# A change to a kernel

A Trainium2 kernel in raw Bass. Each change is traced through the code before it is run; then its result is given, and at the end why.

## The inputs

From the reference program:

~~~python
D_MODEL = 1024
BATCH = 1
SEQ = 256
DEPTH = 1
MLA_HEADS = 8
MLA_Q_RANK = 384
MLA_KV_RANK = 256
MLA_NOPE = 64
MLA_ROPE = 32
MLA_V = 64
MLA_SCALE = 1.0 / math.sqrt(MLA_NOPE + MLA_ROPE)
ROPE_THETA = 10000.0
FOX_HEADS = 8
FOX_DIM = 64
FOX_SCALE = 1.0 / math.sqrt(FOX_DIM)
D_FF = 2816
CONV_WIDTH = 3
BLOCK_Q = 128
EPS = 1e-6
N_ADA = 6
IN_SPLITS = (
    MLA_Q_RANK,
    MLA_KV_RANK,
    MLA_ROPE,
    FOX_HEADS * FOX_DIM,
    FOX_HEADS * FOX_DIM,
    FOX_HEADS * FOX_DIM,
    FOX_HEADS,
    D_MODEL,
    D_MODEL,
)
D_IN = sum(IN_SPLITS)
IN_OFFSETS = tuple(int(v) for v in np.cumsum(IN_SPLITS)[:-1])
D_MIX = D_MODEL
D_CONV = D_MIX // 2
D_ATTN = D_MIX - D_CONV
CONV_GROUPS = 8
HEAD_DIM = 64
V_DIM = 2 * HEAD_DIM
N_HEADS = D_ATTN // V_DIM
Q_WIDTH = N_HEADS * 2 * HEAD_DIM
D_IN_2 = 3 * D_CONV + 2 * Q_WIDTH + N_HEADS * V_DIM
Q_BLOCK = 128
N_EXPERT_GROUPS = 4
EXPERTS_PER_GROUP = 8
TOP_K = 2
D_EXPERT = D_MODEL // 2
_drawn_inputs = setup_inputs
def setup_inputs(seed=0):
    out = dict(first_inputs(seed))
    for name, value in second_inputs(seed + 1).items():
        if name != "x":
            out[name + "_2"] = value
    return out
def setup_inputs(seed=0):
    import zlib
    import numpy as np
    out = dict(_drawn_inputs(seed))
    spreads = {}
    factors = {'q_norm_g': 3.365,
     'kv_norm_g': 2.671,
     'conv_b': 3.641,
     'q_norm_g_2': 2.728,
     'k_norm_g_2': 3.502,
     'lambda_k2_2': 3.998,
     'conv_out_g_2': 11.115,
     'attn_subln_g_2': 12.358,
     'ffn_norm_g_2': 5.17}
    for name, (base, spread) in spreads.items():
        noise = np.random.default_rng([zlib.crc32(name.encode()), seed]).standard_normal(out[name].shape)
        drawn = base * np.exp(spread * noise) if base else spread * noise
        out[name] = __import__('jax').numpy.asarray(drawn.astype(out[name].dtype))
    for name, factor in factors.items():
        out[name] = (out[name] * factor).astype(out[name].dtype)
    return out
~~~

## The kernel

This version passes the check below. Parts that the changes do not touch are left out, as marked.

~~~python
import math
from contextlib import ExitStack
import numpy as np
import concourse.bass as bass
from concourse import mybir
F32 = mybir.dt.float32
F32R = mybir.dt.float32r
I32 = mybir.dt.int32
ALU = mybir.AluOpType
ACT = mybir.ActivationFunctionType
AX_X = mybir.AxisListType.X
P = 128
SEQ = 256
TT = SEQ // P
D = 1024
# ... lines 16 to 32 left out
GROUPS, EPG, D_EXP = 4, 8, 512
EXPERTS = GROUPS * EPG
CAP = 64
PER_IT = 4
UP_A = 6
TURNS = EXPERTS // PER_IT
LG = GROUPS + EXPERTS
PAIRS = EXPERTS // 2
UNIT = 8 * D_EXP
FIRST_BANKS = (3, 1, 6, 7)
# ... lines 43 to 48 stand in the diff
RING1 = 3
CHUNK = 2 * 512
CHUNKS = 4
EARLY, TAIL = 7, 8
ROW = {}
_at = 0
for _name, _n in (("b_ada", 48), ("mix_g", 8), ("q_g", 3), ("kv_g", 2), ("ffn_g", 8), ("fin_g", 8),
                  ("attn_g2", 8), ("conv_w2", 12), ("conv_out_g2", 4), ("subln", 1), ("ffn_g2", 8),
# ... lines 57 to 68 left out
def dense_items():
# ... lines 70 to 83 left out
    o = np.cumsum([0, Q_RANK, KV_RANK + ROPE, 512, 512, 520, 512, 512, 512, 512]).tolist()
    win = {nm: (o[i], o[i + 1] - o[i]) for i, nm in enumerate(["cq", "ckv", "fq", "fk", "fv", "g0", "g1", "g2", "g3"])}
    def in_item(nm, acc):
        c0, n = win[nm]
# ... lines 88 to 93 left out
    for nm, c0, n, k0, kn, slot in (("scale0", D, D, 0, 4, None), ("scale1", D, D, 4, 4, None), ("shift0", 0, 512, 0, 8, 4)):
# ... lines 95 to 137 left out
    loaded, last = [0] * 9, {}
    for it in items:
        loaded[it["slot"]] += 16
        it["loaded"] = loaded[it["slot"]]
        it["before"] = last.get(it["slot"])
        last[it["slot"]] = it
# ... lines 144 to 151 left out
def two_pi_parts():
# ... lines 153 to 158 left out
    return parts + [float(np.float32(rest))]
def build(nc, t, out):
    ctx = ExitStack()
    sems = {}
    def S(name):
        if name not in sems:
            sems[name] = ctx.enter_context(nc.semaphore(name))
        return sems[name]
    def sb(name, shape, dt=F32):
        return ctx.enter_context(nc.sbuf_tensor(name, shape, dt))
    with ctx:
        ps = ctx.enter_context(nc.psum_tensor("ps", [P, 8, 512], F32))
# ... lines 171 to 174 left out
        with nc.sbuf_tensor("wl", [P, CHUNKS, CHUNK], F32R) as wl:
            pass
        slot6 = sb("slot6", [P, SLOT])
        with nc.sbuf_tensor("wh", [P, CHUNKS, CHUNK], F32R) as wh:
# ... lines 179 to 181 left out
        with nc.sbuf_tensor("hL", [P, KD, SEQ], F32R) as hL, nc.sbuf_tensor("hH", [P, KD, SEQ], F32R) as hH:
            pass
        slot7 = sb("slot7", [P, 2 * KD * SEQ])
        with nc.sbuf_tensor("under_y0", [P, 8 * SEQ], F32), nc.sbuf_tensor("y_tok0", [P, D], F32) as y_tok0:
            pass
        aH = sb("aH", [P, 12, SEQ], F32R)
        with nc.sbuf_tensor("under_y1", [P, 8 * SEQ], F32), nc.sbuf_tensor("y_tok1", [P, D], F32) as y_tok1:
            pass
        aL = sb("aL", [P, 12, SEQ], F32R)
        xT = sb("xT", [P, KD, SEQ])
        with nc.sbuf_tensor("eH", [P, D], F32R) as eH, nc.sbuf_tensor("eL", [P, D], F32R) as eL, \
                nc.sbuf_tensor("pick1", [P, TT, 2 * P], F32R) as pick1, nc.sbuf_tensor("pick0", [P, TT, 2 * P], F32R) as pick0:
# ... lines 194 to 202 stand in the diff
        scale_m = sb("scale_m", [P, KD])
        scale_f = sb("scale_f", [P, KD])
        scale_2 = sb("scale_2", [P, KD])
        gain_sq = sb("gain_sq", [P, KD, 2])
        r12 = sb("r12", [P, TT])
        r12_sq = sb("r12_sq", [P, TT])
        eps_r = sb("eps_r", [P, TT])
        ssq_o = sb("ssq_o", [P, N_HEADS2, TT])
        ident = sb("ident", [P, P])
# ... lines 212 to 229 left out
        nFT = sb("nFT", [64 + HEADS, SEQ])
# ... lines 231 to 238 left out
        ada_row = wc[:, 3 * P:3 * P + 512]
        c_rep = y_tok0
        n_sq = wb[:, 0:KD * SEQ].rearrange("p (k n) -> p k n", k=KD)
        n_t = wb[:, KD * SEQ:2 * KD * SEQ].rearrange("p (k n) -> p k n", k=KD)
        n_row = wc[:, 1152:1152 + SEQ]
        CKQ = Q_RANK + KV_RANK + ROPE
        cqkv = wc[:, 0:TT * CKQ].rearrange("p (t n) -> p t n", t=TT)
# ... lines 246 to 251 left out
        rope_tmp = wc[:, 1408:1920].rearrange("p (i n) -> p i n", i=2)
# ... lines 253 to 255 left out
        prob = wc[:, 0:1152].rearrange("p (b n) -> p b n", b=3)
        pT = wc[:, 1152:1920].rearrange("p (b n) -> p b n", b=2)
        r12_sq_b = wc[:, 1408:1408 + SEQ]
# ... lines 259 to 278 left out
        squares_junk = wa[:, 1408:1408 + SEQ].rearrange("p (t n) -> p t n", t=TT)
# ... lines 280 to 282 left out
        def rt(*shape):
            n = int(np.prod(shape))
# ... lines 285 to 303 left out
        sel = eH[:, 0:TT * EXPERTS].rearrange("p (t g e) -> p t g e", t=TT, g=GROUPS)
        tri_r, ones_r = eL[:, 640:640 + P], eL[:, 640 + P:640 + 2 * P]
        later = sb("later", [P, EPG, EPG])
        comb = sb("comb", [P, TT, PAIRS, 3])
# ... lines 308 to 318 left out
        sg = wc[:, 0:512]
        eact = wc[:, 512:1024]
        eactT = wc[:, 1024:1536].rearrange("p (k n) -> p k n", k=4)
# ... lines 322 to 338 left out
        def unit(u):
            i = u % UNITS
            if i in (1, 2):
                return work[:, UNIT * (i - 1):UNIT * i]
            if i in UNIT_RING:
                return ring[:, IT[UNIT_RING[i]]["slot"], 0:UNIT]
            return {0: early[:], 4: slot7[:], 6: wb[:, 0:UNIT], 8: slot3[:, 0:UNIT], 9: slot6[:, 0:UNIT]}[i]
        def unit_loaded(u, passes):
            i = u % UNITS
            if i == 0:
                name = f"slot{EARLY}_loaded"
            elif i in (1, 2):
                name = f"slot{3 + i}_loaded"
            elif i in UNIT_RING:
                name = f"slot{IT[UNIT_RING[i]]['slot']}_loaded"
            else:
                return S(f"unit{i}_loaded"), passes * (16 * unit_loads[i]) + 16 * (u // UNITS + 1)
            return S(name), passes * (16 * unit_loads[i]) + (base_loaded[int(name[4])] + 16 * (u // UNITS + 1))
        unit_loads = [len(range(i, PER_PASS, UNITS)) for i in range(UNITS)]
# ... lines 358 to 360 left out
        def _(sp):
            sp.dma_start(colT[:], W["cols"]).then_inc(S("cols_loaded"), 16)
            def load_unit(u):
                if u < PER_PASS - 1:
                    sp.dma_start(unit(u), W["experts"][u]).then_inc(unit_loaded(u, 0)[0], 16)
                else:
                    half = UNIT // 2
                    sp.dma_start(unit(u)[:, 0:half], W["experts"][u][:, 0:half]).then_inc(unit_loaded(u, 0)[0], 16)
                    sp.dma_start(unit(u)[:, half:UNIT], W["experts"][u][:, half:UNIT]).then_inc(S("quarter_loaded"), 16)
            for it in items:
# ... lines 371 to 373 left out
                elif before:
# ... lines 375 to 398 left out
            def rest_of_pass(used):
                for u in range(UNITS, PER_PASS):
                    sp.wait_ge(S("unit_used"), used + (u - UNITS + 1))
# ... lines 402 to 405 left out
            with sp.If(n > 1):
                with sp.Fori(1, n) as p:
                    used = p * PER_PASS
                    sp.wait_ge(S("unit_used"), used)
# ... lines 410 to 412 left out
            for i in range(6):
                tt, cs = i % 2, (slice(0, 512), slice(512, 768), slice(768, 1024))[i // 2]
                sp.wait_ge(S("y_sum"), n * Y_PASS + max(i - 1, 0))
# ... lines 416 to 418 left out
        def _(pool):
# ... lines 420 to 462 left out
            for i in range(2):
                pool.wait_ge(S("xc_out"), i + 1)
                nc.gpsimd.tensor_tensor(cz[:, 2 * i:2 * i + 2, :], cz[:, 2 * i:2 * i + 2, :],
                                        r12_sq_b.unsqueeze(1).to_broadcast([P, 2, SEQ]), ALU.mult).then_inc(S("xc_scaled"), 1)
# ... lines 467 to 473 left out
        def _(act):
# ... lines 475 to 479 left out
            def split(name, a=0, b=None):
                it = IT[name]
                for ci in range(a, len(it["chunks"]) if b is None else b):
# ... lines 483 to 488 left out
                    nc.scalar.activation(wh[:, c % CHUNKS, 0:n], src, ACT.Copy).then_inc(S("chunk_high"), 1)
# ... lines 490 to 516 left out
            nc.scalar.activation(c_rep[:], ps[:, 2:4, :].rearrange("p a b -> p (a b)"), ACT.Copy).then_inc(S("c_steps"), 1)
# ... lines 518 to 534 left out
            for i in range(2):
                nc.scalar.activation(fqT[:, 2 * i:2 * i + 2, :].rearrange("p a b -> p (a b)"), ps[:, IT["fq"]["acc"] + i, :],
                                     ACT.Copy, scale=FOX_SCALE).then_inc(S("fq_out"), 1)
# ... lines 538 to 540 left out
            for i in range(2):
                nc.scalar.activation(fkT[:, 2 * i:2 * i + 2, :].rearrange("p a b -> p (a b)"), ps[:, IT["fk"]["acc"] + i, :],
                                     ACT.Copy).then_inc(S("fk_out"), 1)
# ... lines 544 to 557 left out
            def uq_out(i):
                for tt in range(TT):
                    nc.scalar.activation(q_tok[:, tt, 4 * i:4 * i + 4, :].rearrange("p h n -> p (h n)"),
                                         ps[:, IT[f"uq{i}"]["acc"] + tt, 0:384], ACT.Copy).then_inc(S("uq_out"), 1)
            def ukv_out(i):
                for tt in range(TT):
# ... lines 564 to 566 left out
                    nc.scalar.activation(v_tok[:, tt, 256 * i:256 * i + 256].rearrange("p (h n) -> p h n", h=4),
                                         kv[:, :, NOPE:NOPE + VDIM], ACT.Copy).then_inc(S("ukv_out"), 1)
# ... lines 569 to 578 left out
            def gate_out(j):
                done(f"g{j}")
                for i in range(2):
                    nc.scalar.activation(sig[:, 4 * j + 2 * i:4 * j + 2 * i + 2, :].rearrange("p a b -> p (a b)"),
                                         ps[:, IT[f"g{j}"]["acc"] + i, :], ACT.Copy).then_inc(S("gate_out"), 1)
            split("g1", 0, 2)
            gate_out(0)
            for i in range(4):
                act.wait_ge(S("k_turned"), i + 1)
                nc.scalar.activation(kT[0:QK, 2 * i:2 * i + 2, :].rearrange("p a b -> p (a b)"), ps[0:QK, 6 + i % 2, :],
                                     ACT.Copy).then_inc(S("kT_out"), 1)
# ... lines 590 to 595 left out
            def turn_out(a):
# ... lines 597 to 599 left out
                nc.scalar.activation(pT[:, a % 2, :], ps[:, 4, 0:3 * P], ACT.Copy).then_inc(S("att_pT"), 1)
            def o_high(j):
                act.wait_ge(S("att_pv"), 2 * j + 2)
                nc.scalar.activation(aH[:, (j + 4) % 8, :], ps[:, 5 + j % 2, 0:SEQ], ACT.Copy).then_inc(S("o_high"), 1)
# ... lines 604 to 626 left out
            for m in range(KD):
# ... lines 628 to 630 left out
                nc.scalar.activation(hH[:, m, :], yF[:, m, :], ACT.Copy).then_inc(S("y_high"), 1)
# ... lines 632 to 654 left out
            def ff_high(j):
# ... lines 656 to 659 left out
                nc.scalar.activation(aH[:, k:k + 2, :], actF[:, j % 2], ACT.Copy).then_inc(S("ff_high"), 1)
# ... lines 661 to 681 left out
            for k in range(KD):
                act.wait_ge(S("xT_ready"), XT_BASE[2] + k + 1)
                nc.scalar.activation(hH[:, k, :], xT[:, k, :], ACT.Copy, scale=scale_2[:, k:k + 1]).then_inc(S("norm_high"), 1)
# ... lines 685 to 689 left out
            nc.scalar.activation(r12_sq_b, ps[:, 5, 0:SEQ], ACT.Copy).then_inc(S("r12_out"), 1)
# ... lines 691 to 699 left out
            for tt in range(TT):
                nc.scalar.activation(v2[:, tt, :], ps[:, IT["v2"]["acc"] + tt, :], ACT.Copy, scale=r12[:, tt:tt + 1])\
# ... lines 702 to 707 left out
            for i in range(2):
                act.wait_ge(S("k2_turned"), i + 1)
                nc.scalar.activation(kT2[:, 2 * i:2 * i + 2, :].rearrange("p a b -> p (a b)"), ps[:, 6 + i, :], ACT.Copy,
                                     scale=colT[:, ROW["kg2"]:ROW["kg2"] + 1]).then_inc(S("kT2_out"), 1)
            done("xc")
            for i in range(2):
                nc.scalar.activation(cz[:, 2 * i:2 * i + 2, :].rearrange("p a b -> p (a b)"), ps[:, IT["xc"]["acc"] + i, :],
                                     ACT.Copy).then_inc(S("xc_out"), 1)
            split("cg", 3)
            N2 = 2 * N_HEADS2
            def turn_out2(h):
# ... lines 719 to 723 left out
                nc.scalar.activation(pT[:, h % 2, :], ps[:, 4, 0:3 * P], ACT.Copy).then_inc(S("diff_pT"), 1)
# ... lines 725 to 733 left out
            def o2_out(h):
                act.wait_ge(S("sub_n"), h + 1)
                for tt in range(TT):
                    ins = nc.scalar.activation(o2[:, tt, h * V2:h * V2 + V2], ps[:, 6 + h % 2, tt * P:tt * P + P], ACT.Copy,
                                               scale=r_o[:, h, tt:tt + 1])
                ins.then_inc(S("o2_out"), 1)
            def high_o2(h):
                act.wait_ge(S("o2_turned"), h + 1)
                nc.scalar.activation(aH[:, 4 + h, :], ps[:, 5 - h % 2, 0:SEQ], ACT.Copy, scale=sub8[:, 0:1])\
# ... lines 743 to 754 left out
            for m in range(4):
                nc.scalar.activation(cy[:, m, :], cz[:, m, :], ACT.Copy, scale=colT[:, w2c + 8 + m:w2c + 9 + m])\
# ... lines 757 to 782 left out
            for m in range(4):
                act.wait_ge(S("mixF"), m + 1)
                nc.scalar.activation(aH[:, m, :], cy[:, m, :], ACT.Copy).then_inc(S("mix_high"), 1)
            split("w2o_conv", 2)
            for i in range(4):
                hf, tt = divmod(i, 2)
                cs = slice(512 * hf, 512 * hf + 512)
                act.wait_ge(S("res_turned"), i + 1)
                nc.scalar.activation(hnH[:, tt, cs], ps[:, 4 + 2 * tt + hf, :], ACT.Copy).then_inc(S("hn_high"), 1)
                nc.scalar.activation(y_tok[tt][:, cs], ps[:, 4 + 2 * tt + hf, :], ACT.Copy).then_inc(S("y_sum"), 1)
            act.wait_ge(S("y_sum"), 4)
            for tt in range(TT):
                if tt:
                    act.wait_ge(S("row_sq"), 1)
                nc.scalar.activation(wc[:, 0:D], y_tok[tt][:], ACT.Square, accum_out=ssq[:, tt:tt + 1]).then_inc(S("row_sq"), 1)
            def gather_out(turn, i, bank):
                act.wait_ge(S("gathered"), turn * 4 + (i + 1))
                for kk in range(2):
                    g2 = ROW["ffn_g2"] + 2 * i + kk
                    ins = nc.scalar.activation(xg[:, 2 * i + kk, :], ps[:, bank, SEQ * kk:SEQ * kk + SEQ], ACT.Copy,
                                               scale=colT[:, g2:g2 + 1])
                ins.then_inc(S("xg_out"), 1)
            def weight_out(pair):
                act.wait_ge(S("pick_turned"), pair + 1)
                for j in range(2):
                    r = slice(64 * j, 64 * j + 64)
                    nc.scalar.activation(w_slot[r, 0:1], ps[r, 5, 256 + j:257 + j], ACT.Copy)
                ins = nc.scalar.activation(w_slot[:, 1:2], ps[:, 5, 258:259], ACT.Copy)
                ins.then_inc(S("w_out"), 1)
            act.wait_ge(S("npass_ready"), 1)
            n = act.value_load(npass[0:1, 0:1], min_val=1, max_val=SEQ // CAP)
            with act.Fori(0, n) as p:
                for i in range(4):
                    gather_out(p * TURNS, i, FIRST_BANKS[i])
                act.wait_ge(S("g_shift"), 1)
                act.wait_ge(S("norm_rstd"), 5)
                for tt in range(TT):
                    ins = nc.scalar.activation(gexp[:, tt, :], gtmp[:, tt, :], ACT.Exp, scale=rstd[:, tt:tt + 1])
                ins.then_inc(S("g_exp"), 1)
                act.wait_ge(S("e_shift"), 1)
                for tt in range(TT):
                    ins = nc.scalar.activation(ed_e[:, tt:tt + 1], ed[:, tt:tt + 1], ACT.Exp, scale=rstd[:, tt:tt + 1])
# ... lines 825 to 859 stand in the diff
        def _(pe):
            def mm(o_, l, r, start, stop):
                return nc.tensor.matmul(o_, l, r, start=start, stop=stop, skip_group_check=True)
            def chunk(name, ci, xh, xl, by_token, banks=None, first=True, last=True, ready=None, between=None):
                it = IT[name]
                n = it["n"]
                b0 = it["acc"] if banks is None else banks
# ... lines 867 to 869 left out
                for kk in range(kn):
# ... lines 871 to 875 left out
                    st, sp_ = first and k == 0, last and k == it["kn"] - 1
                    h = wh[:, c % CHUNKS, kk * n:(kk + 1) * n]
                    l = wl[:, c % CHUNKS, kk * n:(kk + 1) * n]
                    if by_token:
                        for tt in range(TT):
                            ts = slice(tt * P, tt * P + P)
# ... lines 882 to 885 left out
                    else:
                        for m in range(n // P):
                            cs = slice(m * P, m * P + P)
# ... lines 889 to 893 left out
            def linear(name, xh, xl, by_token, banks=None, first=True, last=True, ready=None):
                for ci in range(len(IT[name]["chunks"])):
                    chunk(name, ci, xh, xl, by_token, banks, first, last, ready)
# ... lines 897 to 917 left out
            def turn_cols(i, c0, n):
                pe.wait_ge(S("ada_row"), i)
                for c in range(c0, c0 + n, P):
                    ins = nc.tensor.transpose(ps[:, 6, c:c + P], ada_row[:, c:c + P], ident[:])
                ins.then_inc(S("ada_turned"), 1)
            def ada_turn(n):
                pe.wait_ge(S("ada_row"), n)
                for s in range(4):
                    ins = nc.tensor.transpose(ps[:, 6, s * P:s * P + P], ada_row[:, s * P:s * P + P], ident[:])
                ins.then_inc(S("ada_turned"), 1)
            def norm_totals(n, bank, k0=0, k1=KD):
                rows_n = 2 if n == 2 else 1
                for k in range(k0, k1):
                    pe.wait_ge(S("norm_sq"), SQ_BASE[n] + k + 1)
                    for tt in range(TT):
                        ins = mm(ps[:, bank, rows_n * tt:rows_n * tt + rows_n], n_sq[:, k, tt * P:tt * P + P],
# ... lines 934 to 936 left out
            def norm_spread(ready, count, src, bank, c0=0):
                pe.wait_ge(S(ready), count)
                for tt in range(TT):
                    ins = mm(ps[:, bank, c0 + tt * P:c0 + tt * P + P], src[:, tt:tt + 1].to_broadcast([P, P]), ident[:],
# ... lines 941 to 944 left out
            for k in range(KD):
                ins = mm(ps[:, 2 + k // 4, P * (k % 4):P * (k % 4) + P], cact[:, k:k + 1].to_broadcast([P, P]), ident[:],
# ... lines 947 to 953 left out
            def keep_warm(n):
                for _ in range(n):
                    mm(ps[:, IT["cq"]["acc"], 0:P], ones, ident[:], True, True)
# ... lines 957 to 977 left out
            for j in range(5):
                for tt in range(TT):
                    src = cqkv[:, tt, j * P:j * P + P]
                    ins = nc.tensor.transpose(ps[:, 4 + j // 2, 256 * (j % 2) + P * tt:256 * (j % 2) + P * tt + P], src, ident[:])
# ... lines 982 to 1007 left out
            for i in range(4):
                for src, bank, sem, free in ((q_tok, 4, "q_turned", "qT_out"), (k_tok, 6, "k_turned", "kT_out")):
                    if i >= 2:
                        pe.wait_ge(S(free), i - 1)
                    for hh in range(2):
                        for tt in range(TT):
                            c0 = 256 * hh + P * tt
                            ins = nc.tensor.transpose(ps[0:QK, bank + i % 2, c0:c0 + P], src[:, tt, 2 * i + hh, :], ident[:])
                    ins.then_inc(S(sem), 1)
            def fox_scores(a):
                if a >= 2:
                    pe.wait_ge(S("att_in"), a)
                for tt, (c0, n) in enumerate(((0, P), (P, 2 * P))):
                    for i in range(2):
                        r = slice(64 * i, 64 * i + 64)
                        mm(ps[:, 2 + i, c0:c0 + n], fqT[r, a // 2, tt * P:tt * P + P], fkT[r, a // 2, 0:n], tt == 0, False)
                    for i in range(2):
                        r = slice(64 * i, 64 * i + HEADS)
                        ins = mm(ps[:, 2 + i, c0:c0 + n], ident[r, 64 * i + a + i:64 * i + a + i + 1].to_broadcast([HEADS, P]),
# ... lines 1027 to 1038 left out
            def turn(a):
# ... lines 1040 to 1042 left out
                for i, c0 in enumerate((0, P, 2 * P)):
                    ins = nc.tensor.transpose(ps[:, 4, i * P:i * P + P], prob_of(a)[:, c0:c0 + P], ident[:])
                ins.then_inc(S("att_turned"), 1)
            def values(a):
# ... lines 1047 to 1052 left out
                for i in range(2):
                    mm(ps[64 * i:64 * i + 64, 5 + j % 2, 0:SEQ], v[:, 0, 64 * (h + i):64 * (h + i) + 64], pT[:, i, 0:SEQ], True, False)
# ... lines 1055 to 1155 left out
            def turn_in(src, bank, sem):
                for i in range(2):
                    for hh in range(2):
                        for tt in range(TT):
                            h = 2 * i + hh
                            ins = nc.tensor.transpose(ps[:, bank + i, 256 * hh + P * tt:256 * hh + P * tt + P],
                                                      src[:, tt, h * P:h * P + P], ident[:])
# ... lines 1163 to 1175 left out
            def scores2(h):
                if h:
                    pe.wait_ge(S("att_in"), N1 + 2 * h)
                for tt, (c0, n) in enumerate(((0, P), (P, 2 * P))):
                    for c in range(2):
                        r = slice(64 * c, 64 * c + 64)
# ... lines 1182 to 1184 left out
            def turn2(h):
# ... lines 1186 to 1188 left out
                for i, c0 in enumerate((0, P, 2 * P)):
                    ins = nc.tensor.transpose(ps[:, 4, i * P:i * P + P], prob_of(N1 + 2 * h)[:, c0:c0 + P], ident[:])
                ins.then_inc(S("diff_turned"), 1)
            def turn_o2(h):
# ... lines 1193 to 1195 left out
                for tt in range(TT):
                    ins = nc.tensor.transpose(ps[:, 5 - h % 2, P * tt:P * tt + P], o2[:, tt, h * P:h * P + P], ident[:])
                ins.then_inc(S("o2_turned"), 1)
            def values2(h):
# ... lines 1200 to 1202 left out
                vs = slice(h * V2, h * V2 + V2)
# ... lines 1204 to 1239 left out
            for m in (4, 5, 6, 7, 0, 1, 2, 3):
                if m == 0:
                    pe.wait_ge(S("cy_ready"), 2)
                cs = slice(m * P, m * P + P)
# ... lines 1244 to 1261 left out
            for m in range(4):
                for tt in range(TT):
                    for g in range(2):
                        c0 = 8 * tt + 2 * m + g
                        ins = mm(ps[64 * g:64 * g + 64, 6 + m // 2, 256 * (m % 2) + P * tt:256 * (m % 2) + P * tt + P],
                                 rstd[:, c0:c0 + 1].to_broadcast([P, 64]), ident[:], tt == 0 and m % 2 == 0, True)
# ... lines 1268 to 1276 left out
            def turn_res(i):
                hf, tt = divmod(i, 2)
                for j in range(4):
                    ins = nc.tensor.transpose(ps[:, 4 + 2 * tt + hf, j * P:j * P + P],
                                              xT[:, 4 * hf + j, tt * P:tt * P + P], ident[:])
# ... lines 1282 to 1288 left out
            for m in range(KD):
                cs = slice(m * P, m * P + P)
# ... lines 1291 to 1311 left out
            def gather(parity, i, bank):
                pick = pick_in[parity]
                for kk in range(2):
                    k = 2 * i + kk
                    o_ = ps[:, bank, 256 * kk:256 * kk + 256]
                    for tt in range(TT):
                        mm(o_, hnH[:, tt, k * P:k * P + P], pick[:, tt, :], kk == 0 and tt == 0, False)
                        ins = mm(o_, hnL[:, tt, k * P:k * P + P], pick[:, tt, :], False, tt == TT - 1)
                ins.then_inc(S("gathered"), 1)
            def slots_of(parity, r, pair):
                pick = pick_in[parity].bitcast(F32)
                for tt in range(TT):
                    mm(ps[:, 5, 256:259], pick[:, tt, P * r:P * r + P], comb[:, tt, pair, :], tt == 0, tt == TT - 1)
                for tt in range(TT):
                    ins = nc.tensor.transpose(ps[:, 5, P * tt:P * tt + P], pick[:, tt, P * r:P * r + P], ident[:])
# ... lines 1327 to 1333 stand in the diff
                        k = 4 * half + kk
                        if part == 0 and q % 2 == 0 and k % 2 == 0:
                            pe.wait_ge(S("xg_out"), p * (4 * TURNS) + (2 * q + k // 2 + 1))
                        for j in range(2):
                            c0 = 64 * (2 * (q % 2) + j)
# ... lines 1339 to 1347 stand in the diff
                pe.wait_ge(S("pick_half"), p * (2 * TURNS) + 2)
                for i in range(4):
                    if i % 2 == 0:
                        pe.wait_ge(S("hn_low"), i + 2)
                    gather(0, i, FIRST_BANKS[i])
# ... lines 1353 to 1411 stand in the diff
                    else:
                        pe.wait_ge(S("quarter_loaded"), p * 16 + 16)
# ... lines 1414 to 1432 stand in the diff
            chain = [0]
            V = nc.vector
            def link(ins):
                chain[0] += 1
                ins.then_inc(S("dve_chain"), 1)
                dve.wait_ge(S("dve_chain"), chain[0])
            def split(name, a=0, b=None):
# ... lines 1440 to 1450 left out
            def norm_mean(n, count, bank):
                rows_n = 2 if n == 2 else 1
                dve.wait_ge(S("norm_sum"), count)
                cols = ps[:, bank, 0:rows_n * TT].rearrange("p (t r) -> p r t", t=TT)
# ... lines 1455 to 1491 left out
            for part in two_pi_parts():
                link(V.scalar_tensor_tensor(out=trig[:, 2], in0=trig[:, 1], scalar=-part, in1=cur, op0=ALU.mult, op1=ALU.add))
                cur = trig[:, 2]
            pi_lo = float(np.nextafter(np.float32(math.pi), np.float32(0)))
# ... lines 1496 to 1539 left out
            def scaled(k0, k1):
                for k in range(k0, k1):
                    V.scalar_tensor_tensor(out=n_t[:, k, :], in0=xT[:, k, :], scalar=scale_m[:, k:k + 1], in1=ps[:, 4, 0:SEQ],
# ... lines 1543 to 1832 left out
            for k in range(KD):
                V.scalar_tensor_tensor(out=xT[:, k, :], in0=xT[:, k, :], scalar=colT[:, ROW["fin_g"] + k:ROW["fin_g"] + k + 1],
                                       in1=ps[:, 7, 0:SEQ], op0=ALU.mult, op1=ALU.mult).then_inc(S("xT_ready"), 1)
# ... lines 1836 to 1893 left out
            def taps(tap):
                for m in range(4):
                    dve.wait_ge(S("cy_1"), m + 1)
                    v = cy[:, m, tap:SEQ]
                    col = w2c + 4 * (2 - tap) + m
                    ins = V.scalar_tensor_tensor(out=v, in0=cz[:, m, 0:SEQ - tap], scalar=colT[:, col:col + 1], in1=v,
# ... lines 1900 to 1965 left out
            V.tensor_copy(eL[:, 640:640 + 2 * P], tri_ones[:]).then_inc(S("mixF"), 1)
            for m in range(KD):
                if m == KD - 2:
                    done("w2o_conv")
                elif m % 2 == 0:
# ... lines 1971 to 1973 left out
            def low_tokens(i):
                hf, tt = divmod(i, 2)
                cs = slice(512 * hf, 512 * hf + 512)
                dve.wait_ge(S("hn_high"), i + 1)
                dve.wait_ge(S("y_sum"), i + 1)
# ... lines 1979 to 2013 left out
            def pick_tokens(e0, parity):
                for tt in range(TT):
                    V.tensor_tensor(pick_in[parity][:, tt, :].rearrange("p (e s) -> p e s", e=PER_IT),
                                    slot_no[:].unsqueeze(1).to_broadcast([P, PER_IT, CAP]),
                                    posm[:, tt, e0:e0 + PER_IT].unsqueeze(2).to_broadcast([P, PER_IT, CAP]), ALU.is_equal)\
                        .then_inc(S("pick_half"), 1)
# ... lines 2020 to 2031 left out
            for tt in range(TT):
                V.tensor_copy(comb[:, tt, :, 2], rstd[:, tt:tt + 1].to_broadcast([P, PAIRS]))
# ... lines 2034 to 2051 left out
            dve.wait_ge(S("y_sum"), 4)
            dve.wait_ge(S("npass_ready"), 1)
            n = dve.value_load(npass[0:1, 0:1], min_val=1, max_val=SEQ // CAP)
            with dve.Fori(0, n) as p:
                def add_put(at, tt, c0, n, bank):
                    v = y_tok[tt][:, c0:c0 + n]
                    dve.wait_ge(S("e_put"), p * Y_PASS + (at + 1))
                    dve.wait_ge(S("y_sum"), p * Y_PASS + (at + 1))
                    V.tensor_tensor(v, v, ps[:, bank, 0:n], ALU.add).then_inc(S("y_sum"), 1)
                def low_out(at, c0, n, bank):
# ... lines 2062 to 2092 stand in the diff
def kernel(**inputs):
    import concourse.bacc as bacc
    from concourse.bass_utils import run_bass_kernel_spmd
    nc = bacc.Bacc("TRN2", target_bir_lowering=False, num_devices=1, dynamic_dma_scratch_size=1024)
    given = {k: np.asarray(v) for k, v in inputs.items()}
    def flat(name):
        if name == "w_ada_T":
            return given["w_ada"].reshape(given["w_ada"].shape[-2:]).T
        return given[name].reshape(given[name].shape[-2:])
    def by_row(a, width=P):
        return np.ascontiguousarray(a).reshape(-1, width)
    lam_rows = np.zeros((4, P), np.float32)
    for j, name in enumerate(("lambda_q1_2", "lambda_k1_2", "lambda_q2_2", "lambda_k2_2")):
        lam_rows[j, 0:HEAD2] = given[name].reshape(-1)
    rows = [by_row(given[name]) for name in ("b_ada", "norm_mix_g", "q_norm_g", "kv_norm_g", "norm_ffn_g", "norm_final_g",
                                             "attn_norm_g_2", "conv_w_2", "conv_out_g_2", "attn_subln_g_2", "ffn_norm_g_2")]
    rows += [by_row(np.tile(given[name].reshape(-1), 2)) for name in ("q_norm_g_2", "k_norm_g_2")]
    rows += [lam_rows, by_row(given["conv_w"]), by_row(given["conv_b"]), by_row(given["c"])]
    router = np.concatenate([flat("w_router_group_2"), flat("w_router_expert_2")], axis=1).reshape(KD, P, LG)
    cols = np.concatenate([np.concatenate(rows, axis=0).T, np.tile(given["b_forget"].reshape(1, HEADS), (P, 1)),
                           np.ascontiguousarray(given["positions"].reshape(TT, P).T.astype(np.int32)).view(np.float32),
                           router.transpose(1, 0, 2).reshape(P, KD * LG)], axis=1)
    items, _, _, total = dense_items()
    dense = np.empty(total, np.float32)
    for it in items:
        w = np.concatenate([flat(name)[P * k0:P * (k0 + it["kn"]), c0:c0 + n].reshape(it["kn"], P, n)
                            for name, k0, c0, n in it["srcs"]], axis=2)
# ... lines 2120 to 2132 stand in the diff
    build(nc, t, out)
    nc.finalize()
    res = run_bass_kernel_spmd(nc, [feeds], core_ids=[0])
    return res.results[0]["out"].reshape(1, SEQ, D)
~~~

## The check

Each version is built for the chip and then run in the instruction-level simulator with its race detector on. The run must end, and the outputs must be finite and agree with the reference within bounds. A version can fail by a data race, a semaphore race, a deadlock, NaN or inf, wrong values, a read of memory that it has not written, or a refusal by the build. The simulator fills memory that was never written with NaN and refuses most reads of bytes that still belong to an earlier tile. The race detector takes semaphore waits and drains, with what follows from them, as order. Queue order serves between TensorE's matmuls and transposes, except in the row-tile case below; on another engine it does not order a compute instruction's write after an earlier compute instruction's read, whatever the distance. It also counts as data races, when nothing orders them, two engines on one PSUM bank and 32-partition quadrant, reads included; two matmuls from different row tiles of one tiling mode into one bank and quadrant; and two Pool instructions in which different Q7 cores both read or both write the same 16 partitions, the cores being counted from each operand's start partition. A wait on an engine's compute instruction covers its earlier compute instructions. Most reads of SBUF or PSUM bytes last written under another tensor's name are refused, padding included.

## Change 1, to the kernel above

~~~diff
--- before.py
+++ after.py
@@ -43,6 +43,8 @@
 UNITS = 10
 PER_PAIR = 6
 PER_PASS = PER_PAIR * PAIRS
+GATE_AT = [max(PER_PAIR * q - 2, 0) for q in range(PAIRS)]
+DOWN_AT = [GATE_AT[q + 1] + 4 for q in range(PAIRS - 1)] + [PER_PASS - 2]
 Y_PASS = 4 * PAIRS + 2
 E_PASS = 2 * PAIRS + 1
 SLOT = 8 * 512
@@ -194,9 +196,9 @@
             pass
         wa = sb("wa", [P, 3072])
         wb = sb("wb", [P, 4096])
-        with nc.sbuf_tensor("under_pickT", [P, 1536], F32), nc.sbuf_tensor("pickT", [P, SEQ], F32R) as pickT:
+        with nc.sbuf_tensor("under_pickT", [P, 1536], F32), nc.sbuf_tensor("pickT", [P, 2, SEQ], F32R) as pickT:
             pass
-        wc = sb("wc", [P, 1920])
+        wc = sb("wc", [P, 2048])
         colT = sb("colT", [P, N_COLS])
         adaT = sb("adaT", [P, 6 * KD])
         cact = sb("cact", [P, KD])
@@ -825,35 +827,35 @@
                 ins.then_inc(S("e_exp"), 1)
                 for q in range(PAIRS):
                     pair, next_turn = p * PAIRS + q, p * TURNS + (q // 2 + 1)
+                    gathers = q % 2 and q < PAIRS - 1
+                    if q:
+                        act.wait_ge(S("e_act"), pair)
                     weight_out(pair)
-                    act.wait_ge(S("unit_used"), pair * PER_PAIR + 2)
+                    act.wait_ge(S("unit_used"), p * PER_PASS + (GATE_AT[q] + 2))
                     act.wait_ge(S("w_out"), pair + 1)
                     nc.scalar.activation(sg, ps[:, 0, :], ACT.Silu, scale=w_slot[:, 1:2]).then_inc(S("e_silu"), 1)
-                    def choice_out():
-                        if q:
-                            act.wait_ge(S("e_put"), p * Y_PASS + 4 * q)
-                        nc.scalar.activation(pickT[:], ps[:, 5, 0:SEQ], ACT.Copy).then_inc(S("pickT_out"), 1)
-                    filled = q % 2 and q < PAIRS - 1
-                    if filled:
-                        choice_out()
+                    if q >= 2:
+                        act.wait_ge(S("e_put"), p * Y_PASS + 4 * (q - 1))
+                    nc.scalar.activation(pickT[:, q % 2, :], ps[:, 5, 0:SEQ], ACT.Copy).then_inc(S("pickT_out"), 1)
+                    if gathers:
+                        gather_out(next_turn, 0, 6)
+                        gather_out(next_turn, 1, 7)
+                    if q:
+                        act.wait_ge(S("unit_used"), p * PER_PASS + (DOWN_AT[q - 1] + 1))
+                        nc.scalar.activation(eH[:, 0:512], ps[:, 3, :], ACT.Copy).then_inc(S("e_high"), 1)
+                        if gathers:
+                            gather_out(next_turn, 2, 6)
+                        act.wait_ge(S("unit_used"), p * PER_PASS + (DOWN_AT[q - 1] + 2))
+                        nc.scalar.activation(eH[:, 512:1024], ps[:, 4, :], ACT.Copy).then_inc(S("e_high"), 1)
+                        if gathers:
+                            gather_out(next_turn, 3, 7)
                     act.wait_ge(S("e_turned"), pair + 1)
                     nc.scalar.activation(eactT.rearrange("p a b -> p (a b)"), ps[:, 2, :], ACT.Copy).then_inc(S("e_actT"), 1)
-                    if not filled:
-                        choice_out()
-                    if q % 2 and q < PAIRS - 1:
-                        gather_out(next_turn, 0, 6)
-                        gather_out(next_turn, 1, 7)
-                    act.wait_ge(S("unit_used"), pair * PER_PAIR + 5)
-                    nc.scalar.activation(eH[:, 0:512], ps[:, 3, :], ACT.Copy).then_inc(S("e_high"), 1)
-                    if q < PAIRS - 1:
-                        if q % 2:
-                            gather_out(next_turn, 2, 6)
-                        act.wait_ge(S("unit_used"), pair * PER_PAIR + 6)
-                        nc.scalar.activation(eH[:, 512:1024], ps[:, 4, :], ACT.Copy).then_inc(S("e_high"), 1)
-                        if q % 2:
-                            gather_out(next_turn, 3, 7)
+                act.wait_ge(S("unit_used"), p * PER_PASS + (DOWN_AT[-1] + 1))
+                act.wait_ge(S("e_put"), p * Y_PASS + 4 * (PAIRS - 1))
+                nc.scalar.activation(eH[:, 0:512], ps[:, 0, :], ACT.Copy).then_inc(S("e_high"), 1)
                 act.wait_ge(S("quarter_done"), p + 1)
-                nc.scalar.activation(eH[:, 512:768], ps[:, 4, 0:256], ACT.Copy).then_inc(S("e_high"), 1)
+                nc.scalar.activation(eH[:, 512:768], ps[:, 1, 0:256], ACT.Copy).then_inc(S("e_high"), 1)
                 act.wait_ge(S("unit_used"), p * PER_PASS + PER_PASS)
                 nc.scalar.activation(eH[:, 768:1024], ps[:, 2, 0:256], ACT.Copy).then_inc(S("e_high"), 1)
         @block.tensor
@@ -1327,7 +1329,7 @@
                 ins.then_inc(S("pick_turned"), 1)
             def gate_or_up(p, part, q):
                 for half in range(2):
-                    u = PER_PAIR * q + 2 * part + half
+                    u = GATE_AT[q] + 2 * part + half
                     pe.wait_ge(*unit_loaded(u, p))
                     w = unit(u)
                     for kk in range(4):
@@ -1339,9 +1341,31 @@
                             ins = mm(ps[64 * j:64 * j + 64, part, :], xg[:, k, c0:c0 + 64],
                                      w[:, 2048 * j + 512 * kk:2048 * j + 512 * kk + 512], k == 0, k == KD - 1)
                     ins.then_inc(S("unit_used"), 1)
-            def put(tt, c0, n, bank):
-                mm(ps[:, bank, 0:n], pickT[:, P * tt:P * tt + P], eH[:, c0:c0 + n], True, False)
-                mm(ps[:, bank, 0:n], pickT[:, P * tt:P * tt + P], eL[:, c0:c0 + n], False, True).then_inc(S("e_put"), 1)
+            def down(p, q, hf, bank):
+                pe.wait_ge(*unit_loaded(DOWN_AT[q] + hf, p))
+                w = unit(DOWN_AT[q] + hf)
+                for k in range(4):
+                    for j in range(2):
+                        ins = mm(ps[64 * j:64 * j + 64, bank, :], eactT[:, k, 64 * j:64 * j + 64],
+                                 w[:, 2048 * j + 512 * k:2048 * j + 512 * k + 512], k == 0, k == 3)
+                ins.then_inc(S("unit_used"), 1)
+            def put(q, tt, c0, n, bank):
+                r = slice(P * tt, P * tt + P)
+                mm(ps[:, bank, 0:n], pickT[:, q % 2, r], eH[:, c0:c0 + n], True, False)
+                mm(ps[:, bank, 0:n], pickT[:, q % 2, r], eL[:, c0:c0 + n], False, True).then_inc(S("e_put"), 1)
+            def puts(p, q):
+                pe.wait_ge(S("pickT_out"), p * PAIRS + (q + 1))
+                if q:
+                    pe.wait_ge(S("y_sum"), p * Y_PASS + (4 * q + 4))
+                for hf in range(2):
+                    pe.wait_ge(S("e_low"), p * E_PASS + (2 * q + hf + 1))
+                    for tt in range(TT):
+                        put(q, tt, 512 * hf, 512, (3, 4, 6, 7)[2 * hf + tt])
+            def turn_act(p, q):
+                pe.wait_ge(S("e_act"), p * PAIRS + (q + 1))
+                for f in range(4):
+                    ins = nc.tensor.transpose(ps[:, 2, f * P:f * P + P], eact[:, f * P:f * P + P], ident[:])
+                ins.then_inc(S("e_turned"), 1)
             pe.wait_ge(S("npass_ready"), 1)
             n = pe.value_load(npass[0:1, 0:1], min_val=1, max_val=SEQ // CAP)
             with pe.Fori(0, n) as p:
@@ -1353,59 +1377,45 @@
                 for q in range(PAIRS):
                     pair = p * PAIRS + q
                     turn, parity = p * TURNS + (q // 2 + 1), (q // 2 + 1) % 2
-                    y_sum = p * Y_PASS + 4 * q
-                    filled = q % 2 and q < PAIRS - 1
+                    y_sum = p * Y_PASS + (4 * q - 4)
+                    gathers = q % 2 and q < PAIRS - 1
+                    def next_slots():
+                        pe.wait_ge(S("pickT_out"), pair + 1)
+                        slots_of(parity if q % 2 else (q // 2) % 2, 1 - q % 2, q + 1)
+                    if q == 1:
+                        pe.wait_ge(S("e_silu"), pair)
                     gate_or_up(p, 0, q)
                     if q == 0:
                         pe.wait_ge(S("sel"), 2)
                         slots_of(0, 0, 0)
+                    elif q == 1:
+                        turn_act(p, 0)
+                        pe.wait_ge(S("pickT_out"), pair)
+                        slots_of(0, 1, 1)
+                    else:
+                        puts(p, q - 2)
                     gate_or_up(p, 1, q)
-                    def put_last(half):
-                        for i in (range(0, 2), range(2, 4))[half]:
-                            hf, tt = divmod(i, 2)
-                            put(tt, 512 * hf, 512, (3, 4, 6, 7)[i])
+                    if gathers:
+                        pe.wait_ge(S("pick_half"), turn * 2 + 2)
+                        for i in range(2):
+                            if q > 1:
+                                pe.wait_ge(S("y_sum"), y_sum + (i + 3))
+                            gather(parity, i, 6 + i)
                     if q:
-                        pe.wait_ge(S("e_low"), p * E_PASS + 2 * q)
-                        pe.wait_ge(S("pickT_out"), pair)
-                        if q >= 2:
-                            pe.wait_ge(S("y_sum"), y_sum)
-                        put_last(0)
-                        if filled:
-                            put_last(1)
-                    pe.wait_ge(S("e_act"), pair + 1)
-                    for f in range(4):
-                        ins = nc.tensor.transpose(ps[:, 2, f * P:f * P + P], eact[:, f * P:f * P + P], ident[:])
-                    ins.then_inc(S("e_turned"), 1)
-                    if q and not filled:
-                        put_last(1)
-                    if filled:
-                        pe.wait_ge(S("pickT_out"), pair + 1)
-                        pe.wait_ge(S("pick_half"), turn * 2 + 2)
-                        slots_of(parity, 0, q + 1)
-                        for i in range(2):
-                            pe.wait_ge(S("y_sum"), y_sum + (i + 3))
-                            gather(parity, i, 6 + i)
-                    for hf in range(2):
-                        u = PER_PAIR * q + 4 + hf
-                        if hf == 0:
-                            pe.wait_ge(S("e_actT"), pair + 1)
-                        if q:
-                            pe.wait_ge(S("y_sum"), y_sum + (hf + 1))
-                        if u == PER_PASS - 1:
-                            break
-                        pe.wait_ge(*unit_loaded(u, p))
-                        w = unit(u)
-                        for k in range(4):
-                            for j in range(2):
-                                ins = mm(ps[64 * j:64 * j + 64, 3 + hf, :], eactT[:, k, 64 * j:64 * j + 64],
-                                         w[:, 2048 * j + 512 * k:2048 * j + 512 * k + 512], k == 0, k == 3)
-                        ins.then_inc(S("unit_used"), 1)
-                        if q % 2 == 0 and hf == 0:
-                            pe.wait_ge(S("pickT_out"), pair + 1)
-                            slots_of((q // 2) % 2, 1, q + 1)
-                        if filled:
-                            pe.wait_ge(S("xg_out"), turn * 4 + (hf + 1))
-                            gather(parity, 2 + hf, 6 + hf)
+                        pe.wait_ge(S("e_actT"), pair)
+                        for hf in range(2):
+                            if q > 1:
+                                pe.wait_ge(S("y_sum"), y_sum + (hf + 1))
+                            down(p, q - 1, hf, 3 + hf)
+                            if hf == 0 and q < PAIRS - 1:
+                                next_slots()
+                            if gathers:
+                                pe.wait_ge(S("xg_out"), turn * 4 + (hf + 1))
+                                gather(parity, 2 + hf, 6 + hf)
+                        turn_act(p, q)
+                puts(p, PAIRS - 2)
+                pe.wait_ge(S("e_actT"), p * PAIRS + PAIRS)
+                down(p, PAIRS - 1, 0, 0)
                 for quarter in range(2):
                     if quarter == 0:
                         pe.wait_ge(*unit_loaded(PER_PASS - 1, p))
@@ -1414,19 +1424,19 @@
                     w = unit(PER_PASS - 1)[:, 2048 * quarter:2048 * quarter + 2048]
                     for k in range(4):
                         for j in range(2):
-                            ins = mm(ps[64 * j:64 * j + 64, 4 - 2 * quarter, 0:256], eactT[:, k, 64 * j:64 * j + 64],
+                            ins = mm(ps[64 * j:64 * j + 64, 1 + quarter, 0:256], eactT[:, k, 64 * j:64 * j + 64],
                                      w[:, 1024 * j + 256 * k:1024 * j + 256 * k + 256], k == 0, k == 3)
                     ins.then_inc(S("unit_used" if quarter else "quarter_done"), 1)
                     if quarter == 0:
                         pe.wait_ge(S("e_low"), p * E_PASS + (2 * PAIRS - 1))
                         pe.wait_ge(S("pickT_out"), p * PAIRS + PAIRS)
+                        pe.wait_ge(S("y_sum"), p * Y_PASS + (4 * PAIRS))
                         for tt in range(TT):
-                            put(tt, 0, 512, tt)
-                pe.wait_ge(S("y_sum"), p * Y_PASS + (4 * PAIRS))
+                            put(PAIRS - 1, tt, 0, 512, 3 + tt)
                 for quarter in range(2):
                     pe.wait_ge(S("e_low"), p * E_PASS + (2 * PAIRS + quarter))
                     for tt in range(TT):
-                        put(tt, 512 + 256 * quarter, 256, (6, 7, 3, 5)[2 * quarter + tt])
+                        put(PAIRS - 1, tt, 512 + 256 * quarter, 256, (6, 7, 0, 5)[2 * quarter + tt])
                 pe.wait_ge(S("y_sum"), p * Y_PASS + (Y_PASS + 4))
         @block.vector
         def _(dve):
@@ -2062,31 +2072,35 @@
                     dve.wait_ge(S("e_high"), p * E_PASS + (at + 1))
                     cs = slice(c0, c0 + n)
                     V.tensor_tensor(eL[:, cs], ps[:, bank, 0:n], eH[:, cs].bitcast(F32), ALU.subtract).then_inc(S("e_low"), 1)
+                def add_puts(q):
+                    for i in range(4):
+                        hf, tt = divmod(i, 2)
+                        add_put(4 * q + i, tt, 512 * hf, 512, (3, 4, 6, 7)[i])
                 for q in range(PAIRS):
                     pair = p * PAIRS + q
+                    if q >= 2:
+                        add_puts(q - 2)
                     dve.wait_ge(S("w_out"), pair + 1)
                     dve.wait_ge(S("e_silu"), pair + 1)
-                    dve.wait_ge(S("unit_used"), pair * PER_PAIR + 4)
+                    dve.wait_ge(S("unit_used"), p * PER_PASS + (GATE_AT[q] + 4))
                     V.scalar_tensor_tensor(out=eact, in0=sg, scalar=w_slot[:, 0:1], in1=ps[:, 1, :], op0=ALU.mult, op1=ALU.mult)\
                         .then_inc(S("e_act"), 1)
-                    if q:
-                        for i in range(4):
-                            hf, tt = divmod(i, 2)
-                            add_put(4 * q - 4 + i, tt, 512 * hf, 512, (3, 4, 6, 7)[i])
                     if q % 2 == 0 and q < PAIRS - 2:
                         turn = q // 2 + 1
                         dve.wait_ge(S("pick_turned"), pair + 1)
                         pick_tokens(turn * PER_IT, turn % 2)
-                    low_out(2 * q, 0, 512, 3)
-                    if q < PAIRS - 1:
-                        low_out(2 * q + 1, 512, 512, 4)
-                low_out(2 * PAIRS - 1, 512, 256, 4)
+                    if q:
+                        low_out(2 * q - 2, 0, 512, 3)
+                        low_out(2 * q - 1, 512, 512, 4)
+                add_puts(PAIRS - 2)
+                low_out(2 * PAIRS - 2, 0, 512, 0)
+                low_out(2 * PAIRS - 1, 512, 256, 1)
                 for tt in range(TT):
-                    add_put(4 * PAIRS - 4 + tt, tt, 0, 512, tt)
+                    add_put(4 * PAIRS - 4 + tt, tt, 0, 512, 3 + tt)
                 low_out(2 * PAIRS, 768, 256, 2)
                 for i in range(4):
                     quarter, tt = divmod(i, 2)
-                    add_put(4 * PAIRS - 2 + i, tt, 512 + 256 * quarter, 256, (6, 7, 3, 5)[i])
+                    add_put(4 * PAIRS - 2 + i, tt, 512 + 256 * quarter, 256, (6, 7, 0, 5)[i])
                 V.tensor_scalar(slot_no[:], slot_no[:], float(CAP), None, ALU.add).then_inc(S("slot_next"), 1)
                 dve.wait_ge(S("slot_next"), p + 1)
                 pick_tokens(0, 0)
@@ -2120,13 +2134,16 @@
         dense[it["at"]:it["at"] + w.size] = w.transpose(1, 0, 2).reshape(-1)
     feeds = {"cols": np.ascontiguousarray(cols), "dense": dense,
              "x": np.ascontiguousarray(flat("x").T.reshape(KD, P, SEQ).transpose(1, 0, 2).reshape(P, KD * SEQ))}
-    experts = np.empty((PAIRS, PER_PAIR, P, 2, 4, D_EXP), np.float32)
+    experts = np.empty((PER_PASS, P, 2, 4, D_EXP), np.float32)
     for i, name in enumerate(("w_exp_gate_2", "w_exp_up_2")):
         w = given[name].reshape(PAIRS, 2, 2, 4, P, D_EXP)
-        experts[:, 2 * i:2 * i + 2] = w.transpose(0, 2, 4, 1, 3, 5)
-    experts[:, 4:6] = given["w_exp_down_2"].reshape(PAIRS, 2, 4, P, 2, D_EXP).transpose(0, 4, 3, 1, 2, 5)
+        for half in range(2):
+            experts[np.array(GATE_AT) + (2 * i + half)] = w[:, :, half].transpose(0, 3, 1, 2, 4)
+    w = given["w_exp_down_2"].reshape(PAIRS, 2, 4, P, 2, D_EXP)
+    for hf in range(2):
+        experts[np.array(DOWN_AT) + hf] = w[:, :, :, :, hf].transpose(0, 3, 1, 2, 4)
     last = given["w_exp_down_2"].reshape(PAIRS, 2, 4, P, 2, 2, D_EXP // 2)[-1, :, :, :, 1]
-    experts[-1, -1] = last.transpose(2, 3, 0, 1, 4).reshape(P, 2, 4, D_EXP)
+    experts[-1] = last.transpose(2, 3, 0, 1, 4).reshape(P, 2, 4, D_EXP)
     feeds["experts"] = experts.reshape(PER_PASS, P, UNIT)
     t = {name: nc.dram_tensor(name, a.shape, mybir.dt.from_np(a.dtype), kind="ExternalInput").ap() for name, a in feeds.items()}
     out = nc.dram_tensor("out", (SEQ, D), F32, kind="ExternalOutput").ap()
~~~

### Trace

1. Hunks in order.
- Constants `GATE_AT` and `DOWN_AT` renumber the units.
- `pickT` becomes [P, 2, SEQ] and `wc` grows from 1920 to 2048 columns.
- ACT: new `e_act` wait, `pickT[:, q % 2]`, `eH` copies for pair q-1, and a tail that reads banks 0, 1 and 2.
- PE helpers: `gate_or_up` index, `down`, `put`, `puts`, `turn_act`. Banks 2, 3, 4, 6, 7.
- PE loop: one-pair skew. `puts(p, q - 2)` stands between gate and up, `down` of pair q-1 after up, then a new tail.
- DVE: `add_puts(q-2)`, the product, then `low_out` of pair q-1, and a tail that after `add_puts(PAIRS - 2)` takes banks 0, 1, then 3, 4, then 2, then 6, 7, 0, 5.
- Host: `experts` is packed by the new indices.

2. Unit numbers.
- `GATE_AT` = 0, 4, 10, 16, ..., 88. `DOWN_AT` = 8, 14, ..., 92, 94.
- Pair 0 takes 0-3, pair 1 takes 4-7, down 0 takes 8-9, pair 2 takes 10-13, down 1 takes 14-15. At the end pair 15 takes 88-91, down 14 takes 92-93 and down 15 takes 94-95.
- All 96 indices occur once, and PE uses them in that order, so `unit_used` equals the index plus one.
- The host writes the same indices, and `experts[-1] = last...` replaces unit 95 with the quarter layout. The numbering agrees.

3. Is `pickT` over the right bytes?
- It starts at column 1536 and holds 512 columns, so it ends at 2048, the new end of `wc`. `eactT` ends at 1536.
- ACT writes it and PE reads it, both under the name `pickT`. Growth is 512 bytes per partition; the total cannot be formed from the printed lines.
- Rewriting half q % 2 waits for `e_put` at 4*(q-1), that is, puts 0 to q-2, which include the last reader of that half. Nothing open.

4. First trips, bank 0, bank 5 and `eact`.
- q=0: gate into bank 0, slots into bank 5, up into bank 1.
- q=1: `pe.wait_ge(S("e_silu"), pair)` protects bank 0. `turn_act(p, 0)` waits for `e_act` 1, which also frees bank 1 for the next up. `slots_of(0, 1, 1)` follows `pickT_out` 1, and ACT's earlier `weight_out` reads come before that copy.
- For q>1 the gate has no `e_silu` wait, but `turn_act(p, q-1)` waited for a product that DVE issues after waiting on `e_silu`. Covered.
- DVE rewrites `eact` only after `unit_used` reaches `GATE_AT[q] + 4`, whose up matmuls follow the transposes of q-1 on PE. Covered as well.

5. Could the skew deadlock?
- At q=1 ACT waits for `e_act` 1; DVE needs silu 0 and unit 3, both issued already. `pick_turned` 2 comes from PE before up(1).
- At q=2 DVE begins with `add_puts(0)`, fed by `puts(p, 0)` between gate and up. Those puts need `e_low` 1 and 2, made by DVE at q=1 from `e_high` 1 and 2, which need units 8 and 9.
- No cycle shows here.

6. Gathers and `xg` at q=1.
- Banks 6 and 7 are free because gate(0) waited for `xg_out` 4.
- `gather_out` rewrites `xg` after `gathered`, which follows up(1) in PE order.
- For q>1 the waits `y_sum + (i + 3)` equal 4 + 4(q-2) + i - 1, that is the third and fourth add of puts(q-2), the banks 6 and 7 adds. These hold.

7. Counters.
- `e_high` and `e_low` rise by 2 for q=1 to 15 and by 3 in the tail: 33 = `E_PASS`.
- `y_sum` rises by 60 from puts 0 to 14 and by 6 in the tail: 66 = `Y_PASS`.
- Numbers fit.

8. Do the puts leave alone a bank that is still being read? The loop is:
`pe.wait_ge(S("e_low"), p * E_PASS + (2 * q + hf + 1))`
`put(q, tt, 512 * hf, 512, (3, 4, 6, 7)[2 * hf + tt])`
- For hf=0 the banks are 3 (tt=0) and 4 (tt=1). For hf=1 they are 6 and 7.
- Bank 3 holds down half 0 of that pair; bank 4 holds down half 1, from `down(p, q - 1, hf, 3 + hf)`.
- `low_out(2 * q - 2, 0, 512, 3)` reads bank 3 and `low_out(2 * q - 1, 512, 512, 4)` reads bank 4.
- In `puts(0, 0)` the first wait is `e_low` 1. That covers only the bank 3 subtraction. Put tt=1 then writes bank 4, while the bank 4 subtraction is the one that raises `e_low` to 2. The wait for 2 comes only at hf=1, after the bank 4 write is issued.

9. Is there another order between that subtraction and the put? Take q=2, p=0.
- DVE at q=1 issues the product (`e_act` 2), `low_out(0)` (`e_low` 1), `low_out(1)` (`e_low` 2). At q=2 it begins with `add_put`, which waits for `e_put` from these very puts.
- Before the bank 4 put PE has waited for: `e_act` 2, made before `low_out(1)`; unit loads, fed by `unit_used`; `xg_out` up to 8, made by ACT; `pickT_out` 1; `e_low` 1. `if q:` skips `y_sum` for the argument 0.
- The `xg_out` wait does order ACT's own bank 4 copy, since `gather_out(next_turn, 3, 7)` follows it on ACT. ACT takes no wait on `e_low` there, so nothing is said about DVE.
- A middle trip, iteration q=5, `puts(p, 3)`: `y_sum` 16 means the puts of pair 2 were added, which DVE does at the head of its q=4 turn, before `low_out(7)`. The `e_low` wait is 7, while bank 4 is released by 8. An odd q also lacks the `xg_out` wait, so even ACT's second `eH` copy is not ordered by it.
- The last trip, `puts(p, PAIRS - 2)`: the argument 14 waits for `e_low` 29, bank 4 is released by 30. The same gap.

10. What the gap means. A DVE read of bank 4, all partitions, and a TensorE write of the same bank and columns have no order between them. The Trainium skill's PSUM page says a TensorE write together with a VectorE access of one bank and quadrant is a collision, not an arbitrated access. If the matmul came first, `eL` for the second half would also be wrong.

11. Remaining places.
- `down(p, PAIRS - 1, 0, 0)` reuses bank 0 after `turn_act(p, 15)`, hence after silu 15. Bank 1 follows the product. Bank 2 follows `e_actT` 16.
- Tail puts into banks 3 and 4 wait for `y_sum` 64, all adds of puts 14. Bank 0 is reused after `e_low` 33. These close.
- `eH` rewriting at q waits for `e_put` 4*(q-1), and those puts required `e_low`. Closed.

12. Weighing. The unordered pair of accesses on bank 4 is in every trip that calls `puts`, first in iteration q=2 of the first pass, and rests on printed lines only. No earlier fault in build, space or waits was found. The forecast is a data race on PSUM bank 4 between the hf=0, tt=1 put and DVE's second `low_out`; wrong values would be a later consequence on some schedules.

Verdict before the run: it fails with a data race (chance of passing: 5 in 100).

### Result

The version failed with a data race.

~~~text
PsumBankConflict: PSUM bank conflict (core 0): PE WRITE(ps) and the earlier DVE READ(ps) both use PSUM bank 4, partitions 0-31, and nothing orders them: the earlier instruction is DVE instruction #717 and engine PE is only synchronized with DVE instructions through #716.
Prior Instruction I-10016 : DVE TensorTensor wait:S[e_high]>=R[DVE_tmp_10013] out=[dt.float32r@eL_set+512:[[1024, 128], [1, 512]]] in=[dt.float32@ps_set+2048:[[4096, 128], [1, 512]], dt.float32@eH_set+512:[[1024, 128], [1, 512]]] op=AluOpType.subtract  update:S[e_low]++1
Current Instruction I-6940 :  PE Matmult out=[dt.float32@ps_set+2048:[[4096, 128], [1, 512]]] in=[dt.float32r@eH_set:[[1024, 128], [1, 512]], dt.float32r@pickT_set+128:[[512, 128], [1, 128]]] start_tensor_calc=True stop_tensor_calc=False tile_size=(128, 128) tile_position=(0, 0) 
~~~

## Trying a fix

Steps 8 and 9 found it: the prior DVE subtract from bank 4 raises `e_low` (instruction #717), while PE, synchronized through #716, starts the `hf=0, tt=1` put. One `e_low` wait for `2 * q + 2` before the first put covers both subtractions and keeps the skew and bank order.

~~~diff
--- before.py
+++ after.py
@@ -1358,6 +1358,6 @@
                 if q:
                     pe.wait_ge(S("y_sum"), p * Y_PASS + (4 * q + 4))
+                pe.wait_ge(S("e_low"), p * E_PASS + (2 * q + 2))
                 for hf in range(2):
-                    pe.wait_ge(S("e_low"), p * E_PASS + (2 * q + hf + 1))
                     for tt in range(TT):
                         put(q, tt, 512 * hf, 512, (3, 4, 6, 7)[2 * hf + tt])
~~~

Bank 4 is now written only after DVE's second subtraction, and that also follows ACT's copy of the bank. Every `puts` call already needed this count at `hf=1`, and its producers depend on `down` of the same pair, issued before, so no new cycle or counter change arises. Space is unchanged. The remaining risk is a fault in the skewed loop that this race hid; the printed waits on banks 0, 1, 2, 5, 6 and 7 and on both `pickT` halves hold. Chance of passing: 86 in 100.

The patched version passed the check.

The pass confirms the fault as the tries named it; the patched version was not run on a chip. The patch cures the race but adds slightly more order than needed. Bank 3's put requires only `2 * q + 1`, yet it now waits for `2 * q + 2`, so its possible overlap with the second subtraction is given up. The skew and the bank order stay. No other printed place needs mending.

## Why change 1 failed

The deciding rule is on the Trainium skill's PSUM page: a TensorE write and a VectorE read may not meet in one bank and quadrant. Before the change, `pe.wait_ge(S("e_low"), p * E_PASS + 2 * q)` covered both subtractions ahead of these puts. The page says the hardware does not arbitrate, so a chip is exposed to error 1004 and wrong data (not run).

The trace in hindsight. Step 8 decided it, and step 9 closed the other paths of order. The result bears out that `xg_out` and `e_act` order nothing about the second subtraction. The list of waits in step 9 is not complete: before that put PE has also waited for `pick_half` 4, `pickT_out` 2 and `e_actT` 1. Each of them is raised without waiting for the second subtraction, so the conclusion stands.

One formula in step 6 is false. It says the `y_sum` waits "equal 4 + 4(q-2) + i - 1". In fact `y_sum + (i + 3)` with `y_sum` = 4q - 4 is 4q - 1 + i, which is 4 + 4(q-2) + 3 + i. Its reading as the third and fourth add is right.

The trace named no second fault, and the patched version showed none.

To carry over. When a wait for both halves of a result is split into one wait per half, check for each half that every PSUM bank or buffer it writes has been released before the write, by that half's own wait or by some other order that precedes it. A wait that comes only after the write does not count.
